# A change to a kernel

A Trainium2 kernel in Tile. Each change is traced through the code before it is run; then its result is given, and at the end why.

## The inputs

From the reference program:

~~~python
D_MODEL = 1024
BATCH = 1
SEQ = 256
DEPTH = 1
DEC_BATCH = 1
DEC_SEQ = 1024
PAST_LEN = 128
RET_HEADS = 4
RET_DK = 256
RET_DV = 256
RET_QK_W = RET_HEADS * RET_DK
RET_V_W = RET_HEADS * RET_DV
RET_CHUNK = 128
ROPE_BASE = 10000.0
POOL_WINDOWS = (2, 4, 8, 16)
POOL_GROUPS = 4
POOL_GW = 256
POOL_W = POOL_GROUPS * POOL_GW
MEM_TOKENS = 256
MEM_HEADS = 4
MEM_HD = 256
MEM_W = MEM_HEADS * MEM_HD
N_BRANCH = 3
D_FF = 2816
CONV_W = 3
EPS = 1e-6
IN_SPLITS = (RET_QK_W, 2 * RET_QK_W, 2 * RET_QK_W + RET_V_W, 2 * RET_QK_W + 2 * RET_V_W,
             2 * RET_QK_W + 2 * RET_V_W + POOL_W, 2 * RET_QK_W + 2 * RET_V_W + POOL_W + MEM_W)
IN_COLS = 2 * RET_QK_W + 2 * RET_V_W + POOL_W + MEM_W + N_BRANCH * D_MODEL
kernel_name = "hybrid_retention_pool_memory_encoder"
_drawn_inputs = setup_inputs
def setup_inputs(seed: int = 0) -> dict:
    key = jax.random.key(seed)
    ks = jax.random.split(key, 26)
    f32 = jnp.float32
    def nrm(k, shape, scale):
        return jax.random.normal(k, shape, f32) * scale
    def gain(k, shape):
        return 1.0 + 0.05 * jax.random.normal(k, shape, f32)
    decay_base = jnp.log(2.0 ** (5.0 + jnp.arange(RET_HEADS, dtype=f32)) - 1.0)
    L = DEPTH
    return {
        "x_prompt": nrm(ks[0], (BATCH, SEQ, D_MODEL), 1.0),
        "x_sample": nrm(ks[1], (DEC_BATCH, DEC_SEQ, D_MODEL), 1.0),
        "mem_prompt": nrm(ks[2], (BATCH, MEM_TOKENS, D_MODEL), 1.0),
        "mem_sample": nrm(ks[3], (DEC_BATCH, MEM_TOKENS, D_MODEL), 1.0),
        "g_mix_pre": gain(ks[4], (L, D_MODEL)),
        "g_mix_post": gain(ks[5], (L, D_MODEL)),
        "g_mem": gain(ks[6], (L, D_MODEL)),
        "w_in": nrm(ks[7], (L, D_MODEL, IN_COLS), D_MODEL ** -0.5),
        "decay_fwd": decay_base[None, :] + 0.1 * jax.random.normal(ks[8], (L, RET_HEADS), f32),
        "decay_bwd": decay_base[None, :] + 0.1 * jax.random.normal(ks[9], (L, RET_HEADS), f32),
        "ret_gn": gain(ks[10], (L, RET_V_W)),
        "w_ret_out": nrm(ks[11], (L, RET_V_W, D_MODEL), RET_V_W ** -0.5),
        "pool_w": nrm(ks[12], (L, POOL_GROUPS, POOL_GW, POOL_GW), POOL_GW ** -0.5),
        "pool_scale": gain(ks[13], (L, POOL_W)),
        "w_pool_out": nrm(ks[14], (L, POOL_W, D_MODEL), POOL_W ** -0.5),
        "w_mem_kv": nrm(ks[15], (L, D_MODEL, 2 * MEM_W), D_MODEL ** -0.5),
        "w_mem_out": nrm(ks[16], (L, MEM_W, D_MODEL), MEM_W ** -0.5),
        "w_o": nrm(ks[17], (L, D_MODEL, D_MODEL), D_MODEL ** -0.5),
        "g_ffn_pre": gain(ks[18], (L, D_MODEL)),
        "g_ffn_post": gain(ks[19], (L, D_MODEL)),
        "w_up": nrm(ks[20], (L, D_MODEL, 2 * D_FF), D_MODEL ** -0.5),
        "conv_w": nrm(ks[21], (L, CONV_W, 2 * D_FF), CONV_W ** -0.5),
        "conv_b": nrm(ks[22], (L, 2 * D_FF), 0.02),
        "w_down": nrm(ks[23], (L, D_FF, D_MODEL), D_FF ** -0.5),
    }
def setup_inputs(seed=0):
    import zlib
    import numpy as np
    out = dict(_drawn_inputs(seed))
    spreads = {}
    factors = {'g_mem': 8.0, 'conv_b': 3.553, 'ret_gn': 8.0, 'pool_scale': 8.0}
    for name, (base, spread) in spreads.items():
        noise = np.random.default_rng([zlib.crc32(name.encode()), seed]).standard_normal(out[name].shape)
        drawn = base * np.exp(spread * noise) if base else spread * noise
        out[name] = __import__('jax').numpy.asarray(drawn.astype(out[name].dtype))
    for name, factor in factors.items():
        out[name] = (out[name] * factor).astype(out[name].dtype)
    return out
~~~

## The kernel

This version passes the check below. Parts that the changes do not touch are left out, as marked.

~~~python
from contextlib import ExitStack
import concourse.bass as bass
import concourse.tile as tile
from concourse import mybir
from concourse._compat import with_exitstack
from concourse.masks import make_identity
F32 = mybir.dt.float32
F32R = mybir.dt.float32r
I32 = mybir.dt.int32
AF = mybir.ActivationFunctionType
ALU = mybir.AluOpType
AX = mybir.AxisListType
PSUM = bass.MemoryType.PSUM
DRAM = bass.MemoryType.DRAM
P = 128
D = 1024
TP = 256
TS = 1024
T = TP + TS
KC = D // P
NT = T // P
H = 4
HD = 256
MEM = 256
TM = 2 * MEM
C = 256
NCH = T // C
DFF = 2816
NF = DFF // P
# ... lines 30 to 32 left out
PAD = 16
PW = PAD + TP + PAD + TS + PAD
PCOLS = PW - 2 * PAD
SLOT = 2 * 2 * 642
PK = {}
_o = 0
for _n, _w in (("g_mix_pre", KC), ("g_mem", KC), ("g_ffn_pre", KC), ("ret_gn", KC), ("pool_scale", KC),
               ("conv_w", 2 * NF * 3), ("conv_b", 2 * NF), ("decay_fwd", H), ("decay_bwd", H)):
# ... lines 41 to 45 left out
for _n, _w in ([("ip1", 2), ("cm1j", 2), ("cmi", 2), ("j", 2)]
               + [(f"s{w}", w // 2) for w in WINDOWS] + [(f"e{w}", w // 2 - 1) for w in WINDOWS]):
    KCN[_n] = (_o, _w)
    _o += _w
KC_W = _o
class Weights:
    RAW, RING = 2, 4
    def __init__(self, nc, pool, srcs):
        self.nc, self.pool, self.srcs = nc, pool, srcs
# ... lines 55 to 60 stand in the diff
            self.nc.sync.dma_start(out=t, in_=self.srcs[self.n_load])
            self.raw[self.n_load] = t
            self.n_load += 1
    def split(self):
        if not self.can_split():
            return
        if self.n_split >= self.n_load:
            self.load()
        h = self.pool.tile([P, 1024], F32R, tag="wh", name="wh", bufs=self.RING)
        l = self.pool.tile([P, 1024], F32R, tag="wl", name="wl", bufs=self.RING)
        self.split_to(h[:], l[:])
        self.hl[self.n_split - 1] = (h, l)
# ... lines 73 to 79 stand in the diff
        self.load()
        self.split()
    def take(self, n=1):
        self.n_done = self.n_taken
        while self.n_split < self.n_taken + n:
            self.split()
        out = [self.hl.pop(self.n_taken + i) for i in range(n)]
        self.n_taken += n
        while self.n_split < self.n_taken + 2 and self.can_split():
            self.split()
        return out
    def can_split(self):
        return self.n_split < min(self.limit, self.load_limit, self.n_done + self.RING)
@with_exitstack
def encoder(ctx: ExitStack, tc: tile.TileContext, a: dict):
# ... lines 95 to 101 stand in the diff
    def slot(shape, dt=F32R):
        n = slots["n"]
        slots["n"] += 1
        pool, tag, bufs = (big, "b", 8) if n % 10 < 8 else (slots["bx"], "bx", 2)
        t = pool.tile([P, SLOT], dt, tag=tag, name=tag, bufs=bufs)
        size = 1
        for s in shape:
            size *= s
        v = t[:, 0:size]
        names = "abcd"[:len(shape)]
        if len(shape) > 1:
            v = v.rearrange(f"p ({' '.join(names)}) -> p {' '.join(names)}",
                            **{k: s for k, s in zip(names[1:], shape[1:])})
        return v
    def hilo(src, hi, lo, scale=None):
        if scale is None:
            nc.scalar.activation(hi, src, AF.Copy)
            nc.vector.tensor_tensor(out=lo, in0=src, in1=hi.bitcast(F32), op=ALU.subtract)
        else:
            nc.scalar.activation(hi, src, AF.Copy, scale=scale)
            nc.vector.scalar_tensor_tensor(out=lo, in0=src, scalar=scale, in1=hi.bitcast(F32),
                                           op0=ALU.mult, op1=ALU.subtract)
    def mm3(out, ah, al, bh, bl, first, last):
        nc.tensor.matmul(out, ah, bh, start=first, stop=False)
        nc.tensor.matmul(out, ah, bl, start=False, stop=False)
        nc.tensor.matmul(out, al, bh, start=False, stop=last)
    def rsqrt(pool, v, n, mul):
# ... lines 129 to 131 left out
        nc.vector.tensor_scalar(out=x, in0=v, scalar1=mul, scalar2=EPS, op0=ALU.mult, op1=ALU.add)
        nc.vector.tensor_scalar(out=y[:].bitcast(I32), in0=x[:].bitcast(I32), scalar1=1, scalar2=None,
                                op0=ALU.logical_shift_right)
        nc.vector.tensor_scalar(out=y[:].bitcast(I32), in0=y[:].bitcast(I32), scalar1=-1.0,
                                scalar2=float(0x5F3759DF), op0=ALU.mult, op1=ALU.add)
        for _ in range(3):
            nc.vector.tensor_tensor(out=t, in0=y[:], in1=y[:], op=ALU.mult)
            nc.vector.scalar_tensor_tensor(out=t, in0=t[:], scalar=-0.5, in1=x[:], op0=ALU.mult, op1=ALU.mult)
            nc.vector.scalar_tensor_tensor(out=y, in0=t[:], scalar=1.5, in1=y[:], op0=ALU.add, op1=ALU.mult)
        return y
    def rsqrt_act(pool, v, between=None):
# ... lines 143 to 151 left out
        nc.vector.scalar_tensor_tensor(out=y, in0=t[:], scalar=1.5, in1=y[:], op0=ALU.add, op1=ALU.mult)
        return y
    w_in = a["w_in"]
    srcs = [a["w_kv"][i] for i in range(16)]
    srcs += [w_in[40 + i] for i in range(8)]
    srcs += [w_in[16 + i] for i in range(8)]
    for h in range(H):
        srcs += [w_in[32 + 2 * h], w_in[33 + 2 * h], w_in[2 * h], w_in[2 * h + 1]]
    srcs += [w_in[8 + i] for i in range(8)]
    srcs += [w_in[24 + i] for i in range(8)]
    srcs += [w_in[48 + i] for i in range(24)]
    srcs += [a["w_mem_out"][i] for i in range(8)]
# ... lines 164 to 175 stand in the diff
    warm = const.tile([P, 1], F32, name="warm")
    nc.scalar.activation(warm, ident[:, 0:1], AF.Exp)
    pk = const.tile([P, PK_W], F32, name="pk")
    kc = const.tile([P, KC_W], F32, name="kc")
    def col(name, i=0, n=1):
        o, _ = PK[name]
        return pk[:, o + i:o + i + n]
    def kcol(name):
        o, w = KCN[name]
        return kc[:, o:o + w]
    km_d = [dram.tile([P, 2, TM], F32, name=f"km{h}") for h in range(H)]
    vm_d = [dram.tile([P, 4, HD], F32, name=f"vm{h}") for h in range(H)]
    q_d = [dram.tile([P, NCH, 2, C], F32, name=f"qd{h}") for h in range(H)]
    k_d = [dram.tile([P, NCH, 2, C], F32, name=f"kd{h}") for h in range(H)]
    v_d = [dram.tile([P, NCH, 2, HD], F32, name=f"vd{h}") for h in range(H)]
    g_d = [dram.tile([P, 2, T], F32, name=f"gd{h}") for h in range(H)]
    st_d = [dram.tile([P, 6, 2, HD], F32, name=f"std{h}") for h in range(H)]
    om_d = [dram.tile([P, 2, T], F32, name=f"omd{h}") for h in range(H)]
    yp_d = [dram.tile([P, 2, T], F32, name=f"ypd{h}") for h in range(H)]
    yr_d = [dram.tile([P, 2, T], F32, name=f"yrd{h}") for h in range(H)]
# ... lines 196 to 201 stand in the diff
        for g in list(bg) if step else ():
            try:
                next(g)
            except StopIteration:
                bg.remove(g)
    def drain():
        while bg:
            tick()
    zs = ExitStack()
    ps_mm = zs.enter_context(tc.tile_pool(name="ps_mm", bufs=4, space=PSUM))
    ps_ch = zs.enter_context(tc.tile_pool(name="ps_ch", bufs=4, space=PSUM))
    ds = ExitStack()
    dec = ds.enter_context(tc.tile_pool(name="dec", bufs=1))
# ... lines 215 to 230 left out
    p0 = ExitStack()
    s0 = p0.enter_context(tc.tile_pool(name="s0", bufs=1))
    nc.sync.dma_start(out=pk, in_=a["pk"])
    memT = []
    for c2 in range(4):
        t = s0.tile([P, 2, 2, TM], F32R, name=f"memT{c2}")
        for e in range(2):
            r = s0.tile([P, TM], F32, tag="mtr", name="mtr", bufs=4)
            nc.sync.dma_start(out=r, in_=a["memT"][:, 2 * c2 + e, :])
            if c2 == 0 and e == 0:
                ws.load()
            hilo(r[:], t[:, e, 0, :], t[:, e, 1, :], col("g_mem", 2 * c2 + e))
            memT.append(t[:, e])
            if c2 == 0 and e == 0:
                ws.split()
    mss = s0.tile([P, 4], F32, name="mss")
    mrb = s0.tile([P, TM], F32, name="mrb")
    xss = s0.tile([P, NT], F32, name="xss")
    def load_x(src, n=D, eng=nc.gpsimd):
        r = s0.tile([P, T], F32, tag="xr", name="xr", bufs=4)
        eng.dma_start(out=r[:, 0:n], in_=src)
# ... lines 252 to 265 left out
    def x_stats():
        rs = {i: load_x(a["x"][i]) for i in range(2)}
# ... lines 268 to 288 left out
        def scale(c):
# ... lines 290 to 348 left out
    with tc.tile_pool(name="st0", bufs=3) as stp:
# ... lines 350 to 370 left out
        for h in range(H):
            w2 = ws.take(2)
            for j in range(2):
                b = mmb(2, HD)
                for i in range(2):
                    ts = slice((2 * j + i) * P, (2 * j + i + 1) * P)
                    for c in range(KC):
                        wh, wl = (w[:, (c % 4) * HD:(c % 4 + 1) * HD] for w in w2[c // 4])
                        mm3(b[:, i, :], memT[c][:, 0, ts], memT[c][:, 1, ts], wh, wl, c == 0, c == KC - 1)
                o = stp.tile([P, TM], F32, tag="st", name="st")
                for i in range(2):
                    nc.scalar.activation(o[:, i * HD:(i + 1) * HD], b[:, i, :], AF.Copy,
                                         scale=mrs[:, 2 * j + i:2 * j + i + 1])
# ... lines 384 to 388 left out
    def fm_groups(wh, wl, src, groups=GROUPS):
        for o, n in groups:
            b = mmb(n)
            for c in range(KC):
                cs = slice(c * P, (c + 1) * P)
                mm3(b, wh[:, cs], wl[:, cs], src[c][:, 0, o:o + n], src[c][:, 1, o:o + n], c == 0, c == KC - 1)
            yield o, n, b
    def fm_kouter(wh, wl, src):
        bs = [mmb(n) for _, n in GROUPS]
        for c in range(KC):
            cs = slice(c * P, (c + 1) * P)
# ... lines 400 to 406 left out
    def mem_chain():
# ... lines 408 to 429 left out
        def scores(n):
# ... lines 431 to 433 left out
            for i in range(2):
                for d in range(2):
                    ts = slice(i * P, (i + 1) * P)
# ... lines 437 to 472 left out
        for _ in range(4):
# ... lines 474 to 476 left out
        while 0 not in mq:
# ... lines 478 to 515 left out
    for h in range(H):
        w2 = ws.take(2)
        for j in range(NCH):
            b = mmb(2, HD)
            for i in range(2):
                ts = slice((2 * j + i) * P, (2 * j + i + 1) * P)
                for c in range(KC):
                    wh, wl = (w[:, (c % 4) * HD:(c % 4 + 1) * HD] for w in w2[c // 4])
# ... lines 524 to 535 left out
    def pool_chain():
        pieces = ((PAD, 0, TP), (PAD + TP + PAD, TP, TS))
        for g, w in enumerate(WINDOWS):
# ... lines 539 to 544 left out
            for c in range(2):
# ... lines 546 to 548 left out
                cur, lo, hi = x, PAD - 8, PW - PAD + 7
                step = 1
                while step < w:
# ... lines 552 to 556 left out
                    else:
                        k = step // 2
                        lo, hi = lo + k, hi - k
# ... lines 560 to 600 left out
        (wh, wl), = ws.take()
# ... lines 602 to 613 left out
    def rotary_unit(dst):
        w2 = ws.take(2)
        for (o, n, b1), (_, _, b2) in zip(fm_groups(*w2[0], hT), fm_groups(*w2[1], hT)):
# ... lines 617 to 635 left out
    def state_chain(sp):
# ... lines 637 to 639 left out
        def load(n):
            if n < len(jobs):
                h, c = jobs[n]
                kr[n] = sp.tile([P, 2, C], F32, tag="k1", name="k1", bufs=2)
                vr[n] = sp.tile([P, 2, HD], F32, tag="v1", name="v1", bufs=2)
                nc.sync.dma_start(out=kr[n], in_=k_d[h][:, c])
                nc.sync.dma_start(out=vr[n], in_=v_d[h][:, c])
# ... lines 647 to 661 left out
        def product(n):
            h, c = jobs[n]
            k, (drs, v) = kt.pop(n), vt.pop(n)
            lo, hi = drs[0], drs[-1] + 1
            bs = [chb(hi - lo, HD) for _ in range(2)]
            for d in range(2):
                ds = slice(d * P, (d + 1) * P)
                for i in range(2):
                    mm3(bs[d], k[:, 0, i, ds], k[:, 1, i, ds], v[:, 0, i, lo:hi, :], v[:, 1, i, lo:hi, :],
                        i == 0, i == 1)
            for dr in drs:
                cd = cdec[:, dr * H + h:dr * H + h + 1]
                s = sp.tile([P, 2, HD], F32, tag=f"sb{c}" if dr else "sf", name="s", bufs=1 if dr else 2)
                for d in range(2):
                    b = bs[d][:, dr - lo, :]
                    if dr or c == 1:
                        nc.scalar.activation(s[:, d, :], b, AF.Copy)
                    else:
                        nc.vector.scalar_tensor_tensor(out=s[:, d, :], in0=sf[h][:, d, :], scalar=cd, in1=b,
                                                       op0=ALU.mult, op1=ALU.add)
                if dr == 0:
                    sf[h] = s
                    nc.gpsimd.dma_start(out=st_d[h][:, c - 1], in_=s[:])
                else:
                    sb[c] = s
                    if c == NCH - 1:
                        nc.gpsimd.dma_start(out=st_d[h][:, 5], in_=s[:])
                        for c2 in (NCH - 2, NCH - 3):
                            nc.vector.scalar_tensor_tensor(out=sb[c2], in0=sb[c2 + 1][:], scalar=cd, in1=sb[c2][:],
                                                           op0=ALU.mult, op1=ALU.add)
                            nc.gpsimd.dma_start(out=st_d[h][:, 3 + c2 - 2], in_=sb[c2][:])
        load(0)
        load(1)
        for _ in range(4):
# ... lines 696 to 703 left out
    with tc.tile_pool(name="rgp", bufs=1) as rp:
# ... lines 705 to 716 left out
    def ret_chain(rp):
        jobs = [(h, c) for h in range(H) for c in range(NCH)]
        raw, qkv, st, sts, yn = {}, {}, {}, {}, {}
        def sides(c):
            return ([0] if c > 1 else []) + ([1] if 0 < c < NCH - 1 else [])
        def load(n):
            if n >= len(jobs):
                return
            h, c = jobs[n]
            r = raw[n] = {}
            for nm, src in (("q", q_d[h][:, c]), ("k", k_d[h][:, c]), ("v", v_d[h][:, c])):
                r[nm] = rp.tile([P, 2, C], F32, tag=f"{nm}r", name="qkvr")
                nc.sync.dma_start(out=r[nm], in_=src)
            r["g"] = rp.tile([P, 2, C], F32, tag="gr", name="gr", bufs=3)
            nc.sync.dma_start(out=r["g"], in_=g_d[h][:, :, c * C:(c + 1) * C])
# ... lines 732 to 739 left out
        def split(n):
# ... lines 741 to 743 left out
            for nm in ("k", "q", "v"):
                q[nm] = rp.tile([P, 2, 2, C], F32R, tag=f"{nm}hl", name="qkvhl", bufs=1 if nm == "k" else 2)
# ... lines 746 to 762 left out
        def output(n):
# ... lines 764 to 766 left out
            for i in range(2):
                ts = slice(i * P, (i + 1) * P)
# ... lines 769 to 771 left out
            src = bi
            drs = sides(c)
            if drs:
                s = sts.pop(n)
                lo, hi = drs[0], drs[-1] + 1
                nc.scalar.activation(y, bi, AF.Copy)
                src = y
                for i in range(2):
                    ts = slice(i * P, (i + 1) * P)
# ... lines 781 to 790 left out
            for i in range(2):
                nc.vector.bn_stats(out=bs[:, i, :], in_=src[:, i, :])
                nc.vector.bn_aggr(out=ag[:, i, :], in_=bs[:, i, :])
            rs = rsqrt(rp, ag[:, :, 1], 2, 1.0)
            for i in range(2):
                nc.vector.tensor_scalar(out=y[:, i, :], in0=src[:, i, :], scalar1=ag[:, i, 0:1],
                                        scalar2=rs[:, i:i + 1], op0=ALU.subtract, op1=ALU.mult)
        def transp(n):
            h, c = jobs[n]
            y = yn.pop(n)
# ... lines 801 to 805 left out
            nc.vector.tensor_tensor(out=o, in0=b, in1=raw.pop(n)["g"][:], op=ALU.mult)
            nc.gpsimd.dma_start(out=yr_d[h][:, :, c * C:(c + 1) * C], in_=o[:])
        load(0)
# ... lines 809 to 812 left out
        load(1)
        yield
        for n in range(len(jobs)):
# ... lines 816 to 822 left out
            load(n + 2)
# ... lines 824 to 826 left out
    def gate_unit(m, pool, step):
        (wh, wl), = ws.take()
        for o, n, b in fm_groups(wh, wl, hT):
            gate_out(m, pool, o, n, b)
            tick(step and (n == 512 or m == 0))
    def gate_out(m, pool, o, n, b):
        y = pool.tile([P, 512], F32, tag="gate", name="gate", bufs=3) if pool else stile(n)
        nc.scalar.activation(y[:, 0:n], b, AF.Sigmoid)
        nc.gpsimd.dma_start(out=gate_d[m][:, o:o + n], in_=y[:, 0:n])
    rs_ = ExitStack()
    rp = rs_.enter_context(tc.tile_pool(name="rtp", bufs=1))
    bg.append(ret_chain(rp))
    m = 0
    while bg:
        gate_unit(m, rp, True)
# ... lines 842 to 848 stand in the diff
    acc = [accp.tile([P, T], F32, name=f"acc{i}") for i in range(KC)]
    def xtile():
        return op.tile([P, D], F32, tag="x", name="x", bufs=3)
    def stile(n):
        if n == 512:
            return op.tile([P, 512], F32, tag="h2s", name="h2s", bufs=2)
        return op.tile([P, 256], F32, tag="gate256", name="gate256")
    def load_branch(src, cs):
        out = []
        for c in cs:
            s = slot([2, T])
            for o in (0, T // 2):
                r = xtile()
                nc.sync.dma_start(out=r[:, 0:T // 2], in_=src[c // 2][:, c % 2, o:o + T // 2])
                hilo(r[:, 0:T // 2], s[:, 0, o:o + T // 2], s[:, 1, o:o + T // 2])
            out.append(s)
        return out
    def load_wo(n):
        out = []
        while ws.n_split < wo_at:
            ws.split()
        for _ in range(n):
            s = slot([2, D])
            if ws.n_split >= ws.n_load:
                ws.load()
            ws.split_to(s[:, 0, :], s[:, 1, :])
            out.append(s)
        return out
    def gain(src):
        t = op.tile([P, D], F32, tag="gpost", name="gpost")
        nc.sync.dma_start(out=t, in_=src.to_broadcast([P, D]))
# ... lines 880 to 882 left out
    for c in range(2, KC):
        nc.sync.dma_start(out=acc[c], in_=om_d[c // 2][:, c % 2, :])
    while m < 23:
        gate_unit(m, None, False)
        m += 1
    (wh, wl), = ws.take()
    groups = fm_kouter(wh, wl, hT)
    for c in range(2, KC):
        s = slot([2, T])
        hilo(acc[c][:], s[:, 0, :], s[:, 1, :])
        nxt.append(s)
    for o, n, b in groups:
        gate_out(23, None, o, n, b)
        ws.tick()
    zs.close()
    ps_f = ctx.enter_context(tc.tile_pool(name="ps_f", bufs=8, space=PSUM))
    ps_mm = ps_f
    def merge(br, m, o, n, b, gt):
        if br == 2:
            nc.vector.tensor_tensor(out=acc[m][:, o:o + n], in0=b, in1=gt[:, 0:n], op=ALU.mult)
        else:
            nc.vector.tensor_tensor(out=gt[:, 0:n], in0=b, in1=gt[:, 0:n], op=ALU.mult)
            nc.vector.tensor_tensor(out=acc[m][:, o:o + n], in0=acc[m][:, o:o + n], in1=gt[:, 0:n], op=ALU.add)
    def load_gate(br, m, o, n):
        gt = stile(n)
        nc.sync.dma_start(out=gt[:, 0:n], in_=gate_d[br * 8 + m][:, o:o + n])
        return gt
    for bi, (br, _) in enumerate(branches):
        bT = nxt
        for m in range(KC):
            (wh, wl), = ws.take()
            if m in (0, KC - 1):
                gts = [load_gate(br, m, o, n) for o, n in GROUPS]
                groups = fm_kouter(wh, wl, bT)
                if m:
                    if br:
                        nxt += load_branch(branches[bi + 1][1], range(2, KC))
                    else:
                        wo += load_wo(KC - 4)
                        late = list(zip(groups, gts))
                        groups = ()
                for (o, n, b), gt in zip(groups, gts):
                    merge(br, m, o, n, b, gt)
                    ws.tick()
            else:
                gts = [load_gate(br, m, *GROUPS[0]), None, load_gate(br, m, *GROUPS[2])]
                for i, (o, n, b) in enumerate(fm_groups(wh, wl, bT)):
                    if i == 0:
                        gts[1] = load_gate(br, m, *GROUPS[1])
                    merge(br, m, o, n, b, gts[i])
                    ws.tick()
            if m == KC - 3:
                if br:
                    nxt = load_branch(branches[bi + 1][1], range(2))
                else:
                    wo = load_wo(2)
# ... lines 939 to 945 stand in the diff
        ss = op.tile([P, 3], F32, tag="ss", name="ss", bufs=2)
        for i in range(2):
            nc.vector.tensor_tensor(out=u[:, i * 512:(i + 1) * 512], in0=bs[i], in1=gpost[:, i * 512:(i + 1) * 512],
                                    op=ALU.mult)
            nc.scalar.activation(bs[i], bs[i], AF.Square, scale=D ** -0.5, accum_out=ss[:, i:i + 1])
        yield
        nc.vector.scalar_tensor_tensor(out=ss[:, 0:1], in0=ss[:, 0:1], scalar=EPS, in1=ss[:, 1:2],
                                       op0=ALU.add, op1=ALU.add)
        rs = rsqrt_act(op, ss[:, 0:1])
        yield
        nc.vector.scalar_tensor_tensor(out=x, in0=u[:], scalar=rs[:, 0:1], in1=x[:], op0=ALU.mult, op1=ALU.add)
        nc.gpsimd.dma_start(out=x2_d[t][:], in_=x[:])
        yield
        nc.scalar.activation(v, x[:], AF.Square, scale=D ** -0.5, accum_out=ss[:, 2:3])
        yield
        nc.vector.tensor_scalar(out=ss[:, 2:3], in0=ss[:, 2:3], scalar1=EPS, scalar2=None, op0=ALU.add)
        r2 = rsqrt_act(op, ss[:, 2:3])
        yield
        nc.vector.tensor_scalar(out=v, in0=x[:], scalar1=r2[:, 0:1], scalar2=None, op0=ALU.mult)
        yield
        yield
        for hf in range(2):
            b = fbank()[:].rearrange("p (a b) -> p a b", b=P)
            for i in range(4):
                c = 4 * hf + i
                nc.tensor.transpose(b[:, i, :], v[:, c * P:(c + 1) * P], ident[:])
            s = op.tile([P, 4, P], F32, tag="h2s", name="h2s", bufs=2)
# ... lines 973 to 990 stand in the diff
    def acc_split(n):
        if n < len(order):
            t, c = order[n]
            l = lh[n] = lp.tile([P, 2, P], F32R, tag="lh", name="lh", bufs=LA + 1)
            hilo(acc[c][:, t * P:(t + 1) * P], l[:, 0, :], l[:, 1, :])
    def step():
        for g in list(bg):
            try:
                next(g)
            except StopIteration:
                bg.remove(g)
    def late_merge(i):
        (o, n, b), gt = late[i]
        merge(0, KC - 1, o, n, b, gt)
# ... lines 1005 to 1012 stand in the diff
        acc_split(n + LA)
        l = lh.pop(n)
        for i in range(2):
            cs = slice(i * 512, (i + 1) * 512)
            mm3(bs[i], l[:, 0, :], l[:, 1, :], wo[c][:, 0, cs], wo[c][:, 1, cs], c == 0, c == KC - 1)
        step()
        if c == KC - 2:
            x = xtile()
            nc.sync.dma_start(out=x, in_=a["x"][t])
        if t == 0:
            if c in (0, 1):
                late_merge(c + 1)
# ... lines 1025 to 1067 stand in the diff
    def last_gain(i, hf, b, res):
        cs = slice(hf * 512, (hf + 1) * 512)
        nc.vector.tensor_tensor(out=res[i][:, cs], in0=b, in1=gpost2[0][:, cs], op=ALU.mult)
    def close_tile(t, res, rs, x):
        for h in range(2):
            cs = slice(h * 512, (h + 1) * 512)
            nc.vector.scalar_tensor_tensor(out=res[:, cs], in0=res[:, cs], scalar=rs, in1=x[:, cs],
                                           op0=ALU.mult, op1=ALU.add)
            (nc.sync if h == 0 else nc.scalar if t == NT - 1 else nc.gpsimd).dma_start(out=a["out"][t][:, cs], in_=res[:, cs])
    def load_x2(t):
        x = xtile()
        nc.sync.dma_start(out=x, in_=x2_d[t][:])
        return x
    def close_first(res, ss):
        yield
        nc.vector.tensor_tensor(out=ss[:, 0, :], in0=ss[:, 0, :], in1=ss[:, 1, :], op=ALU.add)
        rs = rsqrt(fp, ss[:, 0, :], 5, 1.0)
        xs = {0: load_x2(0)}
        yield
        for i in range(5):
            if i < 4:
# ... lines 1089 to 1143 stand in the diff
            mm3(bs[i], gl[:, 0, ts], gl[:, 1, ts], w[0][:, cs], w[1][:, cs], k == 0, k == NF - 1)
        for n in range(2 * NF):
            if n == NF:
                for i in range(5):
                    last_half(i, 0, bs[i], res, ss)
                    last_gain(i, 0, bs[i], res)
                bs = [fbank()[:] for _ in range(5)]
            if n % 2 == 0 and n < last:
# ... lines 1152 to 1178 stand in the diff
            else:
                v = ss[:, 0, i:i + 1]
                nc.vector.scalar_tensor_tensor(out=v, in0=v, scalar=EPS, in1=ss[:, 1, i:i + 1],
                                               op0=ALU.add, op1=ALU.add)
                rs = rsqrt_act(fp, v, lambda: last_gain(i, 1, bs[i], res))
                close_tile(5 + i, res[i], rs[:, 0:1], xs.pop(0))
                if i + 3 < 5:
                    xs.append(load_x2(5 + i + 3))
        if hb == 0:
            bg.append(close_first(res, ss))
# ... lines 1189 to 1195 left out
def _prepare(i, np):
# ... lines 1197 to 1202 left out
    fm = lambda v: v.reshape(-1, P).T
    cw = i["conv_w"][0]
    pk = np.concatenate([
        fm(i["g_mix_pre"][0]), fm(i["g_mem"][0]), fm(i["g_ffn_pre"][0]), fm(i["ret_gn"][0]), fm(i["pool_scale"][0]),
        cw.reshape(3, 2 * NF, P).transpose(2, 1, 0).reshape(P, -1), fm(i["conv_b"][0]),
        np.broadcast_to(i["decay_fwd"][0], (P, H)), np.broadcast_to(i["decay_bwd"][0], (P, H))], 1)
    up = _unit_fm(i["w_up"][0], np)
    dn = i["w_down"][0].reshape(NF // 2, 2, P, 2, 512).transpose(3, 0, 2, 1, 4).reshape(NF, P, 1024)
    d = {
        "x": x.reshape(NT, P, D),
        "xT": x.T.reshape(KC, P, T).transpose(1, 0, 2),
        "mem": mem.reshape(4, P, D).transpose(1, 0, 2),
        "memT": mem.T.reshape(KC, P, TM).transpose(1, 0, 2),
        "w_in": np.concatenate([_unit_fm(w_in[:, :2048], np), _unit_tm(w_in[:, 2048:3072], np),
                                _unit_fm(w_in[:, 3072:], np)], 0),
        "w_kv": np.concatenate([_unit_fm(kv[:, :D], np), _unit_tm(kv[:, D:], np)], 0),
# ... lines 1219 to 1221 left out
        "w_o": i["w_o"][0].reshape(KC, P, D),
        "w_up": up,
# ... lines 1224 to 1226 left out
        "g_mix_post": i["g_mix_post"].reshape(1, D),
# ... lines 1228 to 1230 left out
    pos = np.concatenate([p, p + P], 1)
# ... lines 1232 to 1260 left out
~~~

## The check

Each version is built for the chip and then run in the instruction-level simulator with its race detector on. The run must end, and the outputs must be finite and agree with the reference within bounds. A version can fail by a data race, a semaphore race, a deadlock, NaN or inf, wrong values, a read of memory that it has not written, or a refusal by the build. The simulator fills memory that was never written with NaN and refuses most reads of bytes that still belong to an earlier tile. Tile gives a tile its slot at its first write; tiles of one tag take their slots in the order in which the code first writes them, while other ready work may be reordered; a deadlock over slots is found when the kernel is built.

## Change 1, to the kernel above

~~~diff
--- before.py
+++ after.py
@@ -55,6 +55,7 @@
         self.raw, self.hl = {}, {}
         self.n_load = self.n_split = self.n_taken = self.n_done = 0
         self.limit = self.load_limit = len(srcs)
+        self.shared = False
     def load(self):
         if self.n_load < self.load_limit and self.n_load < self.n_split + self.RAW:
             t = self.pool.tile([P, 1024], F32, tag="wr", name="wr", bufs=self.RAW)
@@ -73,7 +74,8 @@
     def split_to(self, h, l):
         r = self.raw.pop(self.n_split)
         self.nc.scalar.activation(h, r[:], AF.Copy)
-        self.nc.vector.tensor_tensor(out=l, in0=r[:], in1=h.bitcast(F32), op=ALU.subtract)
+        eng = self.nc.gpsimd if self.shared and self.n_split % 2 else self.nc.vector
+        eng.tensor_tensor(out=l, in0=r[:], in1=h.bitcast(F32), op=ALU.subtract)
         self.n_split += 1
         self.load()
     def tick(self):
@@ -95,7 +97,7 @@
     nc = tc.nc
     const = ctx.enter_context(tc.tile_pool(name="const", bufs=1))
     dram = ctx.enter_context(tc.tile_pool(name="scratch", bufs=1, space=DRAM))
-    wpool = ctx.enter_context(tc.tile_pool(name="w", bufs=1))
+    wpool = ctx.enter_context(tc.tile_pool(name="w", bufs=1, side="right"))
     big = ctx.enter_context(tc.tile_pool(name="big", bufs=1))
     ctx.enter_context(tc.manual_schedule())
     slots = {"n": 0, "bx": None}
@@ -164,12 +166,13 @@
     srcs += [a["w_pool_out"][i] for i in range(8)]
     srcs += [a["w_ret_out"][i] for i in range(8)]
     srcs += [a["w_o"][i] for i in range(8)]
+    for p in range(NF):
+        srcs += [a["w_up"][p], a["w_up"][NF + p]]
+    down_at = len(srcs)
     for _ in range(2):
-        for p in range(NF):
-            srcs += [a["w_up"][p], a["w_up"][NF + p]]
         srcs += [a["w_down"][i] for i in range(NF)]
     ws = Weights(nc, wpool, srcs)
-    wo_at = len(srcs) - 2 * 3 * NF - KC
+    wo_at = len(srcs) - 4 * NF - KC
     ws.limit = wo_at
     ident = const.tile([P, P], F32, name="ident")
     make_identity(nc, ident[:])
@@ -196,6 +199,7 @@
     gate_d = [dram.tile([P, T], F32, name=f"gtd{i}") for i in range(24)]
     x2_d = [dram.tile([P, D], F32, name=f"x2d{i}") for i in range(NT)]
     h2_d = dram.tile([P, KC, T], F32, name="h2d")
+    fg_d = [dram.tile([P, T], F32, name=f"fgd{i}") for i in range(NF)]
     bg = []
     def tick(step=True):
         ws.tick()
@@ -842,7 +846,9 @@
         m += 1
     rs_.close()
     ds.close()
-    slots["bx"] = ctx.enter_context(tc.tile_pool(name="bx", bufs=1))
+    rights = ExitStack()
+    slots["bx"] = rights.enter_context(tc.tile_pool(name="bx", bufs=1, side="right"))
+    lp = rights.enter_context(tc.tile_pool(name="lhs", bufs=1, side="right"))
     op = ctx.enter_context(tc.tile_pool(name="outp", bufs=1))
     accs = ExitStack()
     accp = accs.enter_context(tc.tile_pool(name="acc", bufs=1))
@@ -939,7 +945,6 @@
                     gpost = gain(a["g_mix_post"])
     def fbank():
         return ps_f.tile([P, 512], F32, tag="mm", name="f")
-    lp = accs.enter_context(tc.tile_pool(name="lhs", bufs=1))
     def finish(t, bs, x):
         u = xtile()
         v = xtile()
@@ -973,18 +978,6 @@
             nc.scalar.activation(s, b, AF.Copy)
             nc.gpsimd.dma_start(out=h2_d[:, 4 * hf:4 * hf + 4, t * P:(t + 1) * P], in_=s[:])
             yield
-    def h2_raw(c, base, r):
-        w = min(642, T - base)
-        nc.sync.dma_start(out=r[:, 0:w], in_=h2_d[:, c, base:base + w])
-        return r[:, 0:w], w
-    def h2_split(c, raw):
-        r, w = raw
-        if c % 2 == 0:
-            hx.append(slot([2, 2, 642]))
-        s = hx[c // 2]
-        hilo(r, s[:, c % 2, 0, 0:w], s[:, c % 2, 1, 0:w], col("g_ffn_pre", c))
-    def wraw():
-        return wpool.tile([P, 1024], F32, tag="wr", name="wr", bufs=Weights.RAW)
     LA = 3
     order = [(t, c) for t in range(NT) for c in range(KC)]
     lh = {}
@@ -1005,8 +998,19 @@
     late_merge(0)
     for n in range(LA):
         acc_split(n)
-    hx = []
-    raw = {}
+    hps = ExitStack()
+    hp_p = None
+    h2p = None
+    def h2_prompt():
+        t = hp_p.tile([P, KC, 2, TP], F32R, name="h2p")
+        for k in range(2):
+            r = hp_p.tile([P, D], F32, tag="hr", name="hr", bufs=3)
+            rv = r[:].rearrange("p (a b) -> p a b", b=TP)
+            nc.sync.dma_start(out=rv, in_=h2_d[:, 4 * k:4 * k + 4, 0:TP])
+            for i in range(4):
+                c = 4 * k + i
+                hilo(rv[:, i, :], t[:, c, 0, :], t[:, c, 1, :], col("g_ffn_pre", c))
+        return t
     for n, (t, c) in enumerate(order):
         if c == 0:
             bs = [fbank()[:] for _ in range(2)]
@@ -1025,43 +1029,233 @@
             elif c in (2, 3):
                 wo += load_wo(1)
             elif c == 4:
-                ws.limit = len(srcs)
+                ws.limit = down_at
                 ws.n_taken = ws.n_done = ws.n_split
                 ws.load_limit = ws.n_split + 4
         if t > 1 and c == 2:
             ws.tick()
         if c == KC - 1:
             bg.append(finish(t, bs, x))
-        pos = (t - 7) * KC + c
-        sched = {6: 0, 8: 1, 10: 2, 12: 3, 18: 4, 19: 5, 21: 6, 22: 7}
-        if pos in (4, 5):
-            raw[pos - 4] = h2_raw(pos - 4, 0, wraw())
-        if pos in sched:
-            k = sched[pos]
-            h2_split(k, raw.pop(k))
-            if k + 2 < KC:
-                raw[k + 2] = h2_raw(k + 2, 0, wraw())
-    ws.load_limit = len(srcs)
-    accs.close()
-    fp = ctx.enter_context(tc.tile_pool(name="ffn", bufs=1))
+        if (t, c) == (NT - 1, KC - LA - 1):
+            accs.close()
+            hp_p = hps.enter_context(tc.tile_pool(name="hp", bufs=1, reuse_waits="tile"))
+            h2p = h2_prompt()
+    ws.load_limit = down_at
+    ws.shared = True
+    rights.close()
+    hcs = ExitStack()
+    hc = hcs.enter_context(tc.tile_pool(name="hc", bufs=1, side="right", reuse_waits="tile"))
+    HS = TS // 2
+    TERMS = ("B11", "T2", "B21", "T1", "T3", "B22", "T4")
+    hcx = {}
+    def h2_slots():
+        ts = [big.tile([P, SLOT], F32R, tag="b", name="b", bufs=8) for _ in range(8)]
+        tx = hc.tile([P, 16, HS], F32R, name="hc")
+        for j, nm in enumerate(TERMS):
+            for c in range(KC // 2):
+                for w in range(2):
+                    i = 8 * j + 2 * c + w
+                    hcx[nm, c, w] = ts[i // 5][:, (i % 5) * HS:(i % 5 + 1) * HS] if i < 40 else tx[:, i - 40, :]
+    def h2_terms():
+        lo, hi = slice(0, HS), slice(HS, TS)
+        h2_slots()
+        rs = {}
+        def load(c):
+            r = rs[c] = hp_p.tile([P, D], F32, tag="hr", name="hr", bufs=3)
+            nc.sync.dma_start(out=r, in_=h2_d[:, c, TP:T])
+        def put(nm, c, src):
+            hilo(src, hcx[nm, c, 0], hcx[nm, c, 1])
+        load(0)
+        load(4)
+        yield
+        for c in range(4):
+            for k in (c, c + 4):
+                nc.scalar.activation(rs[k], rs[k][:], AF.Copy, scale=col("g_ffn_pre", k))
+            r1, r2 = rs.pop(c), rs.pop(c + 4)
+            if c < 3:
+                load(c + 1)
+            yield
+            put("B11", c, r1[:, lo])
+            put("B21", c, r2[:, lo])
+            put("B22", c, r2[:, hi])
+            yield
+            yield
+            for o, x, y in ((r1[:, lo], r1[:, hi], r1[:, lo]), (r1[:, hi], r2[:, hi], r1[:, hi]),
+                            (r2[:, hi], r2[:, hi], r1[:, lo]), (r2[:, lo], r2[:, lo], r2[:, hi])):
+                nc.gpsimd.tensor_tensor(out=o, in0=x, in1=y, op=ALU.subtract)
+            yield
+            put("T1", c, r1[:, lo])
+            put("T3", c, r1[:, hi])
+            yield
+            put("T2", c, r2[:, hi])
+            put("T4", c, r2[:, lo])
+            if c < 3:
+                load(c + 5)
+            yield
+    bg.append(h2_terms())
+    def taps(z, src, n, i):
+        nc.vector.scalar_tensor_tensor(out=z[:, 1:n], in0=src[:, 0:n - 1], scalar=col("conv_w", i),
+                                       in1=z[:, 1:n], op0=ALU.mult, op1=ALU.add)
+        nc.vector.scalar_tensor_tensor(out=z[:, 0:n - 1], in0=src[:, 1:n], scalar=col("conv_w", i + 2),
+                                       in1=z[:, 0:n - 1], op0=ALU.mult, op1=ALU.add)
+    def centre(z, src, u, m):
+        nc.scalar.activation(z, src, AF.Identity, scale=col("conv_w", 3 * (u * NF + m) + 1),
+                             bias=col("conv_b", u * NF + m))
+    for m in range(NF):
+        w2 = ws.take(2)
+        zz = []
+        for u in range(2):
+            b = fbank()[:, 0:TP]
+            wh, wl = w2[u]
+            for c in range(KC):
+                cs = slice(c * P, (c + 1) * P)
+                mm3(b, wh[:, cs], wl[:, cs], h2p[:, c, 0, :], h2p[:, c, 1, :], c == 0, c == KC - 1)
+            z = hp_p.tile([P, TP], F32, tag=f"zp{u}", name="zp", bufs=2)
+            centre(z, b, u, m)
+            taps(z, b, TP, 3 * (u * NF + m))
+            zz.append(z)
+            ws.tick()
+            step()
+        nc.scalar.activation(zz[0], zz[0][:], AF.Gelu_apprx_tanh)
+        nc.gpsimd.tensor_tensor(out=zz[0], in0=zz[0][:], in1=zz[1][:], op=ALU.mult)
+        nc.gpsimd.dma_start(out=fg_d[m][:, 0:TP], in_=zz[0][:])
+    while bg:
+        step()
+    ws.shared = False
+    hps.close()
+    ups = ExitStack()
+    up = ups.enter_context(tc.tile_pool(name="up", bufs=1, reuse_waits="tile"))
+    qraw, qu = {}, {}
+    def quad_load(q):
+        if q < NF:
+            pool, tag = (wpool, "wr") if q % 2 == 0 else (up, "wr2")
+            qraw[q] = [pool.tile([P, 1024], F32, tag=tag, name=tag, bufs=2) for _ in range(2)]
+            for r, i in zip(qraw[q], (q, NF + q)):
+                nc.sync.dma_start(out=r, in_=a["w_up"][i])
+    def unit(src):
+        h = wpool.tile([P, 1024], F32R, tag="wh", name="wh", bufs=Weights.RING)
+        l = wpool.tile([P, 1024], F32R, tag="wl", name="wl", bufs=Weights.RING)
+        hilo(src, h[:], l[:])
+        return h, l
+    def half(h, l, k):
+        return h[:, k * 512:(k + 1) * 512], l[:, k * 512:(k + 1) * 512]
+    def quad_first(q):
+        if q >= NF:
+            return
+        r0, r1 = qraw[q]
+        h, l = unit(r0[:])
+        t = op.tile([P, 2, 512], F32R, tag="x", name="u4", bufs=3)
+        hilo(r1[:, 512:], t[:, 0, :], t[:, 1, :])
+        qu[q] = {"A11": half(h, l, 0), "A12": half(h, l, 1), "A22": (t[:, 0, :], t[:, 1, :])}
+    def quad_sums(q):
+        if q >= NF:
+            return
+        r0, r1 = qraw[q]
+        for o, x, y, f in ((r0[:, 0:512], r0[:, 0:512], r1[:, 0:512], ALU.subtract),
+                           (r1[:, 0:512], r1[:, 0:512], r1[:, 512:], ALU.add),
+                           (r1[:, 512:], r1[:, 512:], r0[:, 0:512], ALU.subtract),
+                           (r0[:, 512:], r0[:, 512:], r1[:, 512:], ALU.subtract)):
+            nc.gpsimd.tensor_tensor(out=o, in0=x, in1=y, op=f)
+    def quad_s12(q):
+        if q < NF:
+            h, l = unit(qraw[q][1][:])
+            qu[q].update(S1=half(h, l, 0), S2=half(h, l, 1))
+    def quad_s34(q):
+        if q < NF:
+            h, l = unit(qraw.pop(q)[0][:])
+            qu[q].update(S3=half(h, l, 0), S4=half(h, l, 1))
+    def product(b, w, nm, first, last):
+        for c in range(4):
+            cs = slice(c * P, (c + 1) * P)
+            for k, (x, y) in enumerate(((0, 0), (0, 1), (1, 0))):
+                nc.tensor.matmul(b, w[x][:, cs], hcx[nm, c, y], start=first and c == k == 0,
+                                 stop=last and c == 3 and k == 2, skip_group_check=True)
+    def uz():
+        return up.tile([P, TS], F32, tag="uz", name="uz", bufs=4)
+    def post(q, ug, uv):
+        zg = uz()
+        centre(zg, ug[:], 0, q)
+        taps(zg, ug, TS, 3 * q)
+        yield
+        nc.scalar.activation(zg, zg[:], AF.Gelu_apprx_tanh)
+        yield
+        zv = uz()
+        centre(zv, uv[:], 1, q)
+        yield
+        taps(zv, uv, TS, 3 * (NF + q))
+        yield
+        nc.gpsimd.tensor_tensor(out=zg, in0=zg[:], in1=zv[:], op=ALU.mult)
+        nc.gpsimd.dma_start(out=fg_d[q][:, TP:T], in_=zg[:])
+    def add(o, x, y):
+        nc.vector.tensor_tensor(out=o, in0=x, in1=y, op=ALU.add)
+    halves = (0, 640)
+    gsl = {}
+    def g_load(hb, k):
+        n = min(4, NF - 4 * k)
+        t = big.tile([P, SLOT], F32, tag="b", name="b", bufs=8)
+        for i in range(n):
+            v = t[:, i * 640:(i + 1) * 640]
+            nc.sync.dma_start(out=v, in_=fg_d[4 * k + i][:, halves[hb]:halves[hb] + 640])
+            gsl[hb, 4 * k + i] = v
+    quad_load(0)
+    quad_first(0)
+    quad_sums(0)
+    quad_s12(0)
+    quad_s34(0)
+    quad_load(1)
+    for q in range(NF):
+        u = qu.pop(q)
+        ba, bb, bc, bd = (fbank()[:] for _ in range(4))
+        final = q == NF - 1
+        if final:
+            ws.n_taken = ws.n_done = ws.n_split = ws.n_load = down_at
+            ws.load_limit = len(srcs)
+            ws.limit = down_at + 1
+        def room(n):
+            if final:
+                ws.limit = down_at + n
+                ws.tick()
+        product(ba, u["A11"], "B11", True, True)
+        us = up.tile([P, HS], F32, tag="us", name="us", bufs=2)
+        nc.scalar.activation(us, ba, AF.Copy)
+        quad_first(q + 1)
+        step()
+        product(bb, u["S2"], "T2", True, True)
+        add(us[:], bb, us[:])
+        quad_sums(q + 1)
+        step()
+        product(ba, u["A12"], "B21", False, True)
+        ug, uv = uz(), uz()
+        nc.scalar.activation(ug[:, 0:HS], ba, AF.Copy)
+        room(2)
+        step()
+        product(bc, u["S1"], "T1", True, True)
+        v = up.tile([P, HS], F32, tag="uv", name="uv", bufs=2)
+        add(v[:], bc, us[:])
+        quad_s12(q + 1)
+        room(3)
+        step()
+        product(bd, u["S3"], "T3", True, True)
+        add(uv[:, HS:TS], bd, v[:])
+        if final:
+            g_load(0, 0)
+        step()
+        product(bc, u["S4"], "B22", False, True)
+        add(ug[:, HS:TS], bc, us[:])
+        quad_s34(q + 1)
+        quad_load(q + 2)
+        room(4)
+        step()
+        product(bd, u["A22"], "T4", False, True)
+        add(uv[:, 0:HS], bd, us[:])
+        bg.append(post(q, ug, uv))
+    ws.limit = len(srcs)
+    while bg:
+        step()
+    ups.close()
+    hcs.close()
+    fp = ctx.enter_context(tc.tile_pool(name="ffn", bufs=1, reuse_waits="tile"))
     gpost2 = []
-    halves = (
-        (0, 0, ((0, 256, 0, 256), (256, 386, 256, 384))),
-        (638, 640, ((639, 322, 640, 320), (958, 322, 960, 320))),
-    )
-    def conv(b, s, n, o, m, u, first, last):
-        z = fp.tile([P, 384], F32, tag=f"z{u}", name="z", bufs=2)
-        wi = 3 * (u * NF + m)
-        ce = o - s
-        nc.scalar.activation(z[:, 0:n], b[:, ce:ce + n], AF.Identity, scale=col("conv_w", wi + 1),
-                             bias=col("conv_b", u * NF + m))
-        l = 1 if first else 0
-        nc.vector.scalar_tensor_tensor(out=z[:, l:n], in0=b[:, ce + l - 1:ce + n - 1], scalar=col("conv_w", wi),
-                                       in1=z[:, l:n], op0=ALU.mult, op1=ALU.add)
-        r = n - 1 if last else n
-        nc.vector.scalar_tensor_tensor(out=z[:, 0:r], in0=b[:, ce + 1:ce + 1 + r], scalar=col("conv_w", wi + 2),
-                                       in1=z[:, 0:r], op0=ALU.mult, op1=ALU.add)
-        return z
     def last_half(i, hf, b, res, ss):
         j = op.tile([P, 512], F32, tag="h2s", name="junk", bufs=2)
         nc.scalar.activation(j, b, AF.Square, scale=D ** -0.5, accum_out=ss[:, hf, i:i + 1])
@@ -1089,55 +1283,32 @@
                 xs[i + 1] = load_x2(i + 1)
             close_tile(i, res[i], rs[:, i:i + 1], xs.pop(i))
             yield
-    for hb, (base, tok0, groups) in enumerate(halves):
-        gs, gls = [], {}
+    NS = (NF + 3) // 4
+    loaded = {0: 1, 1: 0}
+    for hb in range(2):
+        gls = {}
         last = 2 * NF - (8 if hb else 0)
         def g_split(n):
             if n >= 2 * NF:
                 return
             if n < last:
                 g = fp.tile([P, 2, 640], F32R, tag="gl", name="gl", bufs=3)[:]
-            elif n % 2 == 0:
-                gls["pair"] = slot([2, 2, 640])
-                g = gls["pair"][:, 0]
             else:
-                g = gls["pair"][:, 1]
-            hilo(gs[n % NF], g[:, 0, :], g[:, 1, :])
+                if n % 2 == 0:
+                    pair = big.tile([P, SLOT], F32R, tag="b", name="b", bufs=8)
+                    gls["pair"] = pair[:, 0:2560].rearrange("p (a b c) -> p a b c", a=2, b=2)
+                g = gls["pair"][:, n % 2]
+            hilo(gsl[hb, n % NF], g[:, 0, :], g[:, 1, :])
             gls[n] = g
-        for m in range(NF):
-            if m % 4 == 0:
-                gt = slot([min(4, NF - m), 640], F32)
-            gs.append(gt[:, m % 4, :])
-            w2 = ws.take(2)
-            if m == NF - 1:
-                for k in range(2):
-                    g_split(k)
-            for s, wd, o, n in groups:
-                zz = []
-                for u in range(2):
-                    b = fbank()
-                    wh, wl = w2[u]
-                    so = s - base
-                    for c in range(KC):
-                        cs = slice(c * P, (c + 1) * P)
-                        x = hx[c // 2][:, c % 2]
-                        mm3(b[:, 0:wd], wh[:, cs], wl[:, cs], x[:, 0, so:so + wd], x[:, 1, so:so + wd],
-                            c == 0, c == KC - 1)
-                    zz.append(conv(b, s, n, o, m, u, o in (0, TP), o + n in (TP, T)))
-                    ws.tick()
-                nc.scalar.activation(zz[0][:, 0:n], zz[0][:, 0:n], AF.Gelu_apprx_tanh)
-                nc.vector.tensor_tensor(out=gs[m][:, o - tok0:o - tok0 + n], in0=zz[0][:, 0:n],
-                                        in1=zz[1][:, 0:n], op=ALU.mult)
-                step()
-        while bg:
-            step()
+        for k in range(2):
+            g_split(k)
         if hb == 0:
             gpost2.append(gain(a["g_ffn_post"]))
         ss = fp.tile([P, 2, 5], F32, tag="fss", name="fss", bufs=2)
         res = [fp.tile([P, D], F32, tag=f"res{i}", name="res") for i in range(5)]
         bs = [fbank()[:] for _ in range(5)]
         held = []
-        def product(i, n, w):
+        def partial(i, n, w):
             k, gl = n % NF, gls[n]
             ts = slice(i * P, (i + 1) * P)
             cs = slice((k % 2) * 512, (k % 2 + 1) * 512)
@@ -1152,27 +1323,26 @@
                 w, = ws.take()
             elif n == last:
                 held_w = ws.take((2 * NF - last) // 2)
+            while loaded[hb] < NS and loaded[hb] <= n // 4 + 1:
+                g_load(hb, loaded[hb])
+                loaded[hb] += 1
+            if hb == 0 and n > NF and n % 4 == 2 and loaded[1] < 2:
+                g_load(1, loaded[1])
+                loaded[1] += 1
             g_split(n + 2)
             if n < last:
                 for i in range(5):
-                    product(i, n, w)
+                    partial(i, n, w)
                 del gls[n]
             else:
                 held.append((n, held_w[(n - last) // 2]))
             ws.tick()
-            if hb == 0 and n >= 24 and n % 2 == 0:
-                k = (n - 24) // 2
-                if k == 0:
-                    hx = []
-                if 1 <= k <= KC:
-                    h2_split(k - 1, raw.pop(k - 1))
-                if k < KC:
-                    raw[k] = h2_raw(k, halves[1][0], xtile())
+            step()
         if hb:
             xs = [load_x2(5 + i) for i in range(3)]
         for i in range(5):
             for n, w in held:
-                product(i, n, w)
+                partial(i, n, w)
             last_half(i, 1, bs[i], res, ss)
             if not hb:
                 last_gain(i, 1, bs[i], res)
~~~

### Trace

1. Hunks in order.
 - `Weights`: adds `shared`. With it set, odd splits send the low-part subtract to GpSimd (tags wr, wh, wl).
 - `wpool` moves to the right side.
 - `srcs`: one pass of w_up, then two of w_down. `down_at` is added and `wo_at` becomes `len(srcs) - 4 * NF - KC`.
 - `fg_d`: 22 DRAM tiles.
 - `bx` and `lp` become right-side pools under `rights`; the helpers `h2_raw`, `h2_split` and `wraw` go.
 - `h2_prompt` in pool hp (h2p, hr, zp).
 - The wo loop now closes `accs` at (9, 4) and calls `h2_prompt`. `h2_terms` then builds seven Winograd terms in 8 "b" slots plus `hc`.
 - A prompt loop, then a sample loop of seven products over four PSUM banks, with pool up.
 - The down projection reads `fg_d` through `g_load`; `partial` replaces `product`; steps move.

2. Does `wo_at` still point at w_o? The tail after w_o is 2*22 w_up units plus 2*22 w_down units, 88 = 4*NF. Subtracting KC more gives the start of w_o. `down_at` is the end of w_up. Both counts hold.

3. Is the GpSimd subtract legal? r, h and l are all SBUF tiles; no PSUM operand is involved. The term differences, the weight sums and the gate multiply on GpSimd also take SBUF operands only. Legal.

4. Space, in bytes per partition, for the printed pools.
 - const: 512 + 32 + 896 + 160 = 1600. big: 8*10272 = 82176. w: 10*4096 = 40960. outp: 12288 + 4096 + 1024 + 4096 + 64 = 21568.
 - hp: 16384 + 12288 + 4096 = 32768. hc: 16*512*4 = 32768. Sum 211840.
 - In the passing version the stage with acc (40960), bx (20544) and lhs (4096) gives 211904 over the same base.
 - up is 8192 + 4096 + 4096 + 16384 = 32768, equal to hp. The small rsqrt tiles in outp are in neither sum and add the same to both, so the new stage is 64 bytes below one that already built.

5. Are the terms algebraically right? `h2_terms` makes r1lo = B12-B11 (T1), r1hi = B22-B12 (T3), r2hi = B22-T1 (T2), r2lo = B21-T2 (T4 negated). `quad_sums` makes S3 = A11-A21, S1 = A21+A22, S2 = A22-S3 and S4 = A12-S2.
 - ba: A11·B11, then A12·B21 added, gives C11.
 - us = P1 + S2·T2. v = us + S1·T1. uv high = S3·T3 + v = C22.
 - bc + S4·B22 + us = C12. bd + A22·T4 + us = C21, the sign of T4 being already reversed. All four match.

6. Does the second product in a bank accumulate? `product(ba, u["A12"], "B21", False, True)` has no start flag. As the Trainium skill's PSUM page states, ScalarE reads do not touch the written-bits, and the earlier start matmul set them over all 512 columns. The sum is added.

7. Index range of hcx: i = 8*6 + 2*3 + 1 = 55 at most. Entries 0 to 39 fill 8 slots of five 512-wide pieces (2560 of 2568), and 40 to 55 land in `tx` at 0 to 15. In range.

8. Is acc still needed when `accs.close()` runs at (9, 4)? There n = 76, and `acc_split(n + LA)` has just issued n = 79, the last. No later use remains.

9. `h2_prompt` reads `h2_d[:, ..., 0:TP]`, token tiles 0 and 1. Count the yields of `finish`: after the squares, after the first rsqrt, after the x2 store, after the second square, after r2, two after v, then one per `hf`. The store of hf = 0 is emitted in advance 8 and that of hf = 1 in advance 9. `finish(1)` is appended at n = 15 and has stored by n = 24, well before n = 76.

10. Who writes the bytes that `h2_terms` reads? `load` does `nc.sync.dma_start(out=r, in_=h2_d[:, c, TP:T])`, columns 256 to 1279, so token tiles 2 to 9 for channel c. Tile 9 is columns 1152 to 1279, written only by `finish(9)`.
 - At n = 79 the order is `step()`, then `bg.append(finish(t, bs, x))`; `finish(9)` has had no advance.
 - `finish(8)`, appended at n = 71, has had 8 advances (n = 72 to 79), so its hf = 1 store is still due.
 - After the loop come limits, `rights.close()`, the hc pool and definitions, then `bg.append(h2_terms())`. The printed hunk is continuous there and contains no `step()` and no drain; the only `while bg: step()` stands after the prompt loop.

11. First trip of the prompt loop, m = 0, u = 0: `step()` advances `finish(8)` (its last store), then `finish(9)` (advance 1: gain product and squares), then `h2_terms`, whose body up to the first yield runs `h2_slots()`, `load(0)` and `load(4)`.
 - Those two loads are issued before the code has emitted the write of columns 1152 to 1279 of channels 0 and 4.
 - Step 2 issues `load(1)` after c = 0's first yield; `finish(9)` is at advance 2.
 - `finish(9)` writes channels 0 to 3 at step 8 and channels 4 to 7 at step 9.

12. Can dependency tracking close that? The read precedes the write in the traced program. Tracking can only make the later store wait for the earlier load (write after read); it cannot turn the order round. `h2_d` is one DRAM tile with `bufs=1`, written once per region, so those 128 columns hold no earlier data. The loads of channels 0, 4 and 1 therefore fetch never-written bytes on every schedule.

13. What follows if the load goes through: the loaded tile is scaled by `nc.scalar.activation(rs[k], rs[k][:], AF.Copy, ...)` at step 2, so NaN fill would enter B21, T1 and the rest. The origin is the read of unwritten scratch.

14. Remaining places, briefly. `g_load(0, 0)` is issued in the last q, after T3's product, and reads `fg_d[0..3]` columns 0 to 639, whose posts were emitted many quads before. `g_load(0, k)` for later k comes in the down loop, after the drain of bg. `last_gain` and `close_first` keep their partners; `step()` inside the down loop drives `close_first`.

15. Weighing: the algebra, space and PSUM accumulation close. The load in step 11 runs ahead of its producer on every schedule, before any other doubtful point. The forecast is a failure by reading unwritten DRAM, with NaN as its possible visible form.

Verdict before the run: it reads memory that it has not written, or goes out of bounds (chance of passing: 6 in 100).

### Result

The version produced NaN or inf.

~~~text
NonfiniteError: h2d_151 has 16384 nan elements, 12.5%
~~~

## Trying a fix

Step 11 found it. `load` reads 128 x 1024 elements of `h2d_151`; the 16384 NaNs are 128 x 128, or 12.5%: tile 9's columns, which `finish(9)` writes only at advances 8 and 9. `h2_terms` must hold its first `load` until every `finish` has ended.

~~~diff
--- before.py
+++ after.py
@@ -1066,4 +1066,6 @@
         def put(nm, c, src):
             hilo(src, hcx[nm, c, 0], hcx[nm, c, 1])
+        while len(bg) > 1:
+            yield
         load(0)
         load(4)
~~~

In step 10 `finish(9)` is removed from `bg` before `h2_terms` resumes, so both stores precede `load(0)`. `h2_terms` then needs about 25 more advances, and the prompt loop gives 44 in all, with a drain behind it. Tiles and their order of first writes stay the same. What remains is a fault in the sample or down stages that the NaN hid; their sums, slots and ring counts hold on a recount. Chance of passing: 77 in 100.

The patched version passed the check.

The pass confirms the cause and cures the fault: all stores of `finish(9)` now come before `load(0)`. The patched version was not run on a chip. "until every `finish` has ended" asks too much: the second store, at advance 9, would do, and the patch waits for advance 10. It relies on no other waiting generator in `bg`.

## Why change 1 failed

Dependency tracking orders a read only after writes that are already emitted, so a generator that consumes scratch must emit each read after the stores of the bytes that the read takes. `finish(8)`, with its store of channels 4 to 7 still due at n = 79, stands ahead in `bg` and stores in the same `step()` before `load(4)`; only tile 9 is missing. A chip would be harmed too: nothing makes the load wait for the later store, so it would take stale scratch.

The old kernel was protected by its placement: the last-token loads came in the down loop, after `while bg: step()`.

The trace in hindsight. The forecast was right. Steps 10 to 12 decided it.

Step 10 is false in "the only `while bg: step()`": a second one stands after the sample loop. Neither comes before the first loads, so its conclusion holds.

Step 11 is false in "Step 2 issues `load(1)` after c = 0's first yield": `load(1)` stands before that yield, after the one that follows `load(4)`; the advance number is right.

Step 12's list, "channels 0, 4 and 1", is incomplete: `load(5)` runs at advance 7, also before the store of channels 4 to 7 at advance 9.

Step 13 is false in "NaN fill would enter B21, T1 and the rest": tile 9 is columns 896 to 1023 of the loaded tile, in its `hi` half, while B21 and B11 take the `lo` half, so past the load the NaN would enter B22 and T1 to T4 but neither of those two; the run stopped at the load itself, whose source `h2d_151` the message names, so it entered none of them.

The patched version passed with the same Winograd, space and PSUM code that steps 4 to 7 closed.

To carry over. When work is moved into generators advanced in turn, count, for each read of scratch, the advances to the last store of the bytes that it takes against the advances to the read, since a read emitted first gets no wait.
